# A change to a kernel

A Trainium2 kernel in Tile. Each change is traced through the code before it is run; then its result is given, and at the end why.

## The inputs

From the reference program:

~~~python
D_MODEL = 2048
BATCH = 1
SEQ = 512
DEPTH = 1
GRID_W = 64
CTX_LEN = 256
EPS = 1e-6
NEG_INF = -1e30
CONV_CH = D_MODEL // 4
CONV_K = 31
NA_HEADS = 16
NA_HD = D_MODEL // 32
NA_DIM = NA_HEADS * NA_HD
NA_KH_MAX = 8
NA_KW = 16
NA_QB = 16
NA_KB = 32
HG_HEADS = 4
HG_DK = D_MODEL // 16
HG_DV = HG_DK
HG_DIM = HG_HEADS * HG_DK
HG_CHUNK = 64
MIX_DIM = CONV_CH + NA_DIM + HG_DIM
OFF_NA = 2 * CONV_CH
OFF_HG = OFF_NA + 3 * NA_DIM
IN_DIM = OFF_HG + 5 * HG_DIM
N_GROUPS = 4
EXP_PER_GROUP = 8
N_EXPERTS = N_GROUPS * EXP_PER_GROUP
TOP_K = 2
D_EXPERT = D_MODEL // 4
MOE_BLOCK = 128
kernel_name = "hybrid_conv_natten_hgrn2_hmoe_dit"
_drawn_inputs = setup_inputs
def setup_inputs(seed: int = 0) -> dict:
    key = jax.random.key(seed)
    ks = jax.random.split(key, 26)
    f32 = jnp.float32
    D = D_MODEL
    inv = D ** -0.5
    def nrm(k, shape, s):
        return jax.random.normal(k, shape, f32) * s
    return {
        "x": nrm(ks[0], (BATCH, SEQ, D), 1.0),
        "c": nrm(ks[1], (BATCH, D), 1.0),
        "ctx": nrm(ks[2], (BATCH, CTX_LEN, D), 1.0),
        "c_ctx": nrm(ks[3], (D,), 1.0),
        "w_ada": nrm(ks[4], (DEPTH, D, 6 * D), 0.5 * inv),
        "b_ada": nrm(ks[5], (DEPTH, 6 * D), 0.02),
        "g_mix": 1.0 + nrm(ks[6], (DEPTH, D), 0.02),
        "g_ffn": 1.0 + nrm(ks[7], (DEPTH, D), 0.02),
        "w_in": nrm(ks[8], (DEPTH, D, IN_DIM), inv),
        "conv_w": nrm(ks[9], (DEPTH, CONV_K, CONV_CH), CONV_K ** -0.5),
        "conv_b": nrm(ks[10], (DEPTH, CONV_CH), 0.02),
        "conv_ln_g": 1.0 + nrm(ks[11], (DEPTH, CONV_CH), 0.02),
        "conv_ln_b": nrm(ks[12], (DEPTH, CONV_CH), 0.02),
        "na_rpb": nrm(ks[13], (DEPTH, NA_HEADS, 2 * NA_KH_MAX - 1, 2 * NA_KW - 1), 0.1),
        "hgrn_lb": nrm(ks[14], (DEPTH, 2, HG_DIM), 0.5),
        "hgrn_norm_g": 1.0 + nrm(ks[15], (DEPTH, HG_DIM), 0.02),
        "w_out": nrm(ks[16], (DEPTH, MIX_DIM, D), MIX_DIM ** -0.5),
        "w_router_group": nrm(ks[17], (DEPTH, D, N_GROUPS), inv),
        "b_router_group": nrm(ks[18], (DEPTH, N_GROUPS), 0.01),
        "w_router_expert": nrm(ks[19], (DEPTH, D, N_EXPERTS), inv),
        "b_router_expert": nrm(ks[20], (DEPTH, N_EXPERTS), 0.01),
        "w_exp_gate": nrm(ks[21], (DEPTH, N_EXPERTS, D, D_EXPERT), inv),
        "w_exp_up": nrm(ks[22], (DEPTH, N_EXPERTS, D, D_EXPERT), inv),
        "w_exp_down": nrm(ks[23], (DEPTH, N_EXPERTS, D_EXPERT, D), D_EXPERT ** -0.5),
        "g_final": 1.0 + nrm(ks[24], (D,), 0.02),
    }
def setup_inputs(seed=0):
    import zlib
    import numpy as np
    out = dict(_drawn_inputs(seed))
    spreads = {}
    factors = {'ctx': 2.679,
     'b_ada': 2.992,
     'g_mix': 8.0,
     'g_ffn': 4.912,
     'conv_b': 33.758,
     'conv_ln_g': 24.355,
     'conv_ln_b': 23.146,
     'na_rpb': 8.0,
     'hgrn_norm_g': 8.0,
     'b_router_group': 7.736,
     'b_router_expert': 8.0,
     'g_final': 8.318}
    for name, (base, spread) in spreads.items():
        noise = np.random.default_rng([zlib.crc32(name.encode()), seed]).standard_normal(out[name].shape)
        drawn = base * np.exp(spread * noise) if base else spread * noise
        out[name] = jnp.asarray(drawn.astype(out[name].dtype))
    for name, factor in factors.items():
        out[name] = (out[name] * factor).astype(out[name].dtype)
    return out
~~~

## The kernel

This version passes the check below. Parts that the changes do not touch are left out, as marked.

~~~python
from collections import deque
from contextlib import ExitStack
import concourse.bass as bass
import concourse.tile as tile
from concourse import mybir
from concourse._compat import with_exitstack
F32 = mybir.dt.float32
F32R = mybir.dt.float32r
BF16 = mybir.dt.bfloat16
U8 = mybir.dt.uint8
AF = mybir.ActivationFunctionType
ALU = mybir.AluOpType
AX = mybir.AxisListType
PSUM = bass.MemoryType.PSUM
P = 128
D = 2048
KT = D // P
T = 512
L = 256
# ... lines 20 to 24 left out
NE = 32
NL = 4 + NE
# ... lines 27 to 38 left out
STEPS = (0, 3, 3, 2, 2, 1, 1, 1, 1, 1, 1, 0, 0)
# ... lines 40 to 44 left out
def hybrid_block_kernel(ctx: ExitStack, tc: tile.TileContext, I, out):
# ... lines 46 to 48 left out
    const = ctx.enter_context(tc.tile_pool(name="const", bufs=1))
# ... lines 50 to 52 left out
    def bank(name):
        return psum.tile([P, 512], F32, name=name, tag="bg")
    s_work, s_x = (ctx.enter_context(ExitStack()) for _ in range(2))
    slab = ctx.enter_context(tc.tile_pool(name="slab", bufs=1))
    work = s_work.enter_context(tc.tile_pool(name="work", bufs=1))
    xpool = s_x.enter_context(tc.tile_pool(name="xpool", bufs=1, side="right"))
    vec = work.tile([P, I["vec"].shape[1]], F32, name="vec")
    nc.sync.dma_start(vec, I["vec"])
    cf = const.tile([P, 256], F32, name="cf")
    nc.sync.dma_start(cf, I["cf"])
    onesc = work.tile([P, P], F32, name="onesc")
    nc.gpsimd.memset(onesc, 1.0 / 512)
    ident = cf[:, 0:128]
# ... lines 66 to 79 left out
    mods = const.tile([P, 6, KT, 2], F32, name="mods")
# ... lines 81 to 98 left out
    def split(w, n=512, scale=None):
        wh, wl = split_tiles(n)
        if scale:
            nc.scalar.mul(wh, w, scale)
            nc.vector.scalar_tensor_tensor(wl, w, scale, wh.bitcast(F32), op0=ALU.mult, op1=ALU.subtract)
        else:
            nc.scalar.copy(wh, w)
            nc.vector.tensor_sub(wl, w, wh.bitcast(F32))
        return wh, wl
    cs = work.tile([P, KT, 32], F32, name="cs", tag="bias", bufs=2)
    nc.gpsimd.memset(cs, 0.0)
    nc.vector.tensor_copy(cs[:, :, 0:2], sc)
    xs = []
    for k in range(KT):
        x_t = t2(f"x{k}")
        nc.sync.dma_start(x_t, I["xT"][k])
        xs.append(x_t)
    seq = deque()
# ... lines 117 to 119 left out
    def head_load():
        n, k, q = seq.popleft()
        if n == "st":
            w = raw("w_st")
            nc.sync.dma_start(w[:, 0:384], I["w_st"][k, q])
        else:
# ... lines 126 to 131 left out
            nc.sync.dma_start(w, I["w_ada1"][k, :, 2 * q:2 * q + 2])
        here[n, k, q] = w
    def head_get(*key):
        while seq and (len(here) < AHEAD or key not in here):
            head_load()
        return here.pop(key)
    ss = bank("ss")
    for k in range(KT):
        sq = t2("sq")
        nc.scalar.activation(sq, xs[k], AF.Square)
        if k % 4 == 0:
            acc0 = sq
        else:
            nc.vector.tensor_add(acc0, acc0, sq)
# ... lines 146 to 149 left out
    def head_mm(k, q, acc):
        w = head_get("ada", k, q)
        for i in range(2):
            kt = 2 * q + i
            g = kt % 4
            nc.tensor.matmul(acc[32 * g:32 * g + 32, 0:256], cs[:, kt, :], w[:, 256 * i:256 * i + 256],
                             start=kt < 4, stop=kt >= KT - 4, tile_position=(0, 32 * g))
    def head_mods(k, a_s):
        pm = bank("pm")
# ... lines 159 to 162 left out
        nc.vector.tensor_scalar(mods[:, 1, k, :], pm[:, 2:4], b_ada[:, k:k + 1], None, op0=ALU.add)
        nc.vector.tensor_scalar(mods[:, 0, k, :], t, g_mix[:, k:k + 1], None, op0=ALU.mult)
    def modulated(k):
        x_t, a, b = xs[k], mods[:, 0, k, 0:1], mods[:, 1, k, 0:1]
        nc.scalar.activation(xh[:, k, 0:T], x_t, AF.Identity, bias=b, scale=a)
# ... lines 168 to 177 left out
    def start_products(k):
        units_ = []
        for u in range(NSTART):
            if k == 0:
                ps0[u] = (mmbank if u < 4 else bank)(f"p_start{u}")
            wh, wl = wst[k, u // 3]
            sl = slice(128 * (u % 3), 128 * (u % 3) + 128)
            units_.append((ps0[u], wh[:, sl], wl[:, sl]))
# ... lines 186 to 191 left out
    def run(q, n):
        for _ in range(min(n, len(q))):
            q.popleft()()
# ... lines 195 to 200 left out
    def head_rows(k):
        acc = bank("acc")
        for q in range(8):
            head_mm(k, q, acc)
        a_s = t1("a_s")
        nc.scalar.copy(a_s, acc[:, 0:256])
        return a_s
    def head_tile(k):
        nc.vector.tensor_mul(xs[k], xs[k], rstd)
        for half in range(2):
            wst[k, half] = split(head_get("st", k, half)[:, 0:384], 384)
# ... lines 212 to 221 left out
    def context():
        acc = None
        for j, x_t in enumerate(xcs):
            sq = t2("sq", shape=[P, 2, L])
            nc.scalar.activation(sq, x_t, AF.Square)
            if j:
                nc.gpsimd.tensor_tensor(acc, acc, sq, op=ALU.add)
            else:
                acc = sq
# ... lines 231 to 234 left out
        ssc = bank("ssc")
        for j in range(2):
            nc.tensor.matmul(ssc[:, 0:L], ones, acc[:, j], start=j == 0, stop=j == 1)
# ... lines 238 to 245 left out
        rows = r[:, None, :].to_broadcast([P, 2, L])
        for j in range(LEAD + 8):
            if j < 8:
                nc.gpsimd.tensor_tensor(xcs[j], xcs[j], rows, op=ALU.mult)
            j -= LEAD
            if j < 0:
                continue
            for i in range(2):
                k, x_t = 2 * j + i, xcs[j][:, i]
                nc.scalar.activation(x_t, x_t, AF.Identity, bias=mods[:, 1, k, 1:2], scale=mods[:, 0, k, 1:2])
            h, l = (t[:, 2 * j:2 * j + 2, T:S] for t in (xh, xl))
            nc.scalar.copy(h, xcs[j])
# ... lines 258 to 261 left out
    for v in range(3):
        m = t1("cm")
        nc.sync.dma_start(m, I["cmask"][:, v])
        nc.gpsimd.tensor_copy(cmask[:, v], m)
    for v in range(0, 8, 4):
        m = t2("lm", shape=[P, 4, P])
        nc.sync.dma_start(m, I["lmask"][:, v:v + 4])
# ... lines 269 to 274 left out
    taps = deque()
    stages = deque()
    mod_ops, late_ops = deque(), deque()
    def step(n=1):
        cost, rest = 0.0, []
        for _ in range(n):
            while stages:
                try:
                    y = next(stages[0])
                    cost += y if isinstance(y, float) else LEVEL if callable(y) else STEP
                    if callable(y):
                        rest.append(y)
                    break
                except StopIteration:
                    stages.popleft()
        return cost, rest
    def rest_of_mods():
        loads = deque()
        def load(j, kt):
            w = raw("w_ada2")
            nc.sync.dma_start(w, I["w_ada2"][j, :, kt])
            loads.append(w)
# ... lines 297 to 299 left out
        def one(j, kt):
# ... lines 301 to 304 left out
            if kt == 0:
                accs[j] = t2("m_acc") if j < 12 else ob["pool"].tile([P, 512], F32, name="m_acc", tag="m_acc", bufs=2)
                nc.vector.tensor_scalar(accs[j], loads.popleft(), s, None, op0=ALU.mult)
            else:
                nc.vector.scalar_tensor_tensor(accs[j], loads.popleft(), s, accs[j],
                                               op0=ALU.mult, op1=ALU.add)
        def total(j):
            a = accs.pop(j)
            sums = bank("sums")
            for i in range(4):
                nc.tensor.matmul(sums[32 * i:32 * i + 32, 0:128], ones[:, 0:32], a[:, cc(i)], start=True, stop=True,
                                 tile_position=(0, 32 * i))
            rows = t1("rows", shape=[P, 128]) if j < 12 else ob["pool"].tile([P, 128], F32, name="rows", tag="rows")
            nc.scalar.copy(rows, sums[:, 0:128])
            yield
            pm = bank("pm")
            nc.tensor.matmul(pm[:, 0:4], rows, strips if j < 12 else lastc[:, 2 * KT:], start=True, stop=True)
            cols = small("cols", 4) if j < 12 else ob["pool"].tile([P, 4], F32, name="cols", tag="cols")
            nc.scalar.copy(cols, pm[:, 0:4])
            yield
            which, k0 = j // 4, 4 * (j % 4)
            m = mods[:, 2 + which, k0:k0 + 4, 0]
# ... lines 327 to 334 left out
        mod_ops.append(first)
        sums = None
        for j, kt in seq:
            ops = mod_ops if j < 12 else late_ops
            ops.append(lambda j=j, kt=kt: one(j, kt))
            if j % 12 and kt in SUMS:
                ops.append(sums)
# ... lines 342 to 345 left out
    def conv_in(j, pa_, pg):
        hp = t2("hp")
        nc.scalar.activation(hp, pg, AF.Sigmoid)
        nc.vector.tensor_mul(hp, pa_, hp)
        mix[j] = t2(f"mix{j}")
        def tap(k):
# ... lines 352 to 355 left out
            o, i = slice(max(0, -d), T - max(0, d)), slice(max(0, d), T - max(0, -d))
            nc.vector.scalar_tensor_tensor(mix[j][:, o], hp[:, i], conv_w[:, j, k:k + 1], mix[j][:, o],
                                           op0=ALU.mult, op1=ALU.add)
        for k in [CK // 2] + [k for k in range(CK) if k != CK // 2]:
            taps.append(lambda k=k: tap(k))
    def conv_norm(calm):
# ... lines 362 to 366 left out
        pmu, mu = bank("mu"), t2("cmu")
        nc.tensor.matmul(pmu, onesc, tot, start=True, stop=True)
        nc.scalar.copy(mu, pmu)
        yield
        sqs = []
        for j in range(4):
            nc.vector.tensor_tensor(mix[j], mix[j], mu, op=ALU.subtract)
            sqs.append(t2("csq"))
            nc.scalar.activation(sqs[j], mix[j], AF.Square)
            yield
        for j in range(3):
            nc.gpsimd.tensor_tensor(sqs[0], sqs[0], sqs[j + 1], op=ALU.add)
        yield
        yield
        var = bank("var")
        nc.tensor.matmul(var, onesc, sqs[0], start=True, stop=True)
        v, r = t2("rs_v"), t2("rs_r")
        nc.scalar.copy(v, var)
# ... lines 385 to 395 left out
        while not calm():
            yield
        for j in range(4):
            nc.scalar.activation(mix[j], mix[j], AF.Silu, bias=ln_b[:, j:j + 1], scale=ln_g[:, j:j + 1])
    def chunks(t):
        return t.rearrange("p (c t) -> p c t", t=P)
    def cc(c):
        return slice(128 * c, 128 * c + 128)
# ... lines 404 to 421 left out
    def copy_in(ps):
        v, vc = t2("iv"), t1("ivc")
        nc.scalar.copy(v, ps[0])
        nc.scalar.copy(vc, ps[1][:, 0:L])
# ... lines 426 to 430 left out
    def hgrn(h, z, vals, q, g):
# ... lines 432 to 436 left out
        A = t2("A")
# ... lines 438 to 462 left out
        def products(b, keys, queries, other=0):
            for c in range(4):
                for j in range(2):
                    s_, t_ = 128 * c + 64 * j, 128 * c + 64 * (j ^ other)
                    nc.tensor.matmul(b[64 * j:64 * j + 64, t_:t_ + 64], keys[:, s_:s_ + 64], queries[:, t_:t_ + 64],
                                     start=True, stop=True, tile_position=(0, 64 * j))
        def quarter(t, j, i):
            return t[64 * j:64 * j + 64, :, 64 * i:64 * i + 64]
        def take(b, l):
            for j in range(2):
                if l == 6:
                    nc.scalar.copy(quarter(chunks(A), j, 1 - j), quarter(chunks(b), j, 1 - j))
                    continue
                mk = quarter(lmask, j, j)[:, l:l + 1].to_broadcast([64, 4, 64])
                to, new = quarter(chunks(A), j, j), quarter(chunks(b), j, j)
                if l == 0:
                    nc.vector.tensor_tensor(to, new, mk, op=ALU.mult)
                else:
                    nc.vector.copy_predicated(to, mk, new)
        def level_mm(l):
            b = lv[l] = bank("lv")
# ... lines 484 to 486 left out
        b0, b1 = bank("vt0"), bank("vt1")
        for c in range(4):
            nc.tensor.transpose(b0[:, cc(c)], iv[:, cc(c)], ident)
        for c in range(2):
            nc.tensor.transpose(b1[:, cc(c)], ivc[:, cc(c)], ident)
        yield level(0)
        v, vc = t2("vtok"), t1("vtokc")
        nc.scalar.copy(v, b0)
        nc.scalar.copy(vc, b1[:, 0:L])
# ... lines 496 to 512 left out
        bt = [bank("kt0"), bank("kt1"), bank("ktc")]
        ktl = [t2("ktl0"), t2("ktl1"), t2("ktlc")]
        for d in range(2):
            for c in order[d][:3]:
                nc.tensor.transpose(bt[d][:, cc(c)], kh[d][:, cc(c)], ident)
            for c in range(2):
                nc.tensor.transpose(bt[2][:, cc(2 * d + c)], z[d][2][:, cc(c)], ident)
        yield
        nc.scalar.copy(ktl[0][:, 0:384], bt[0][:, 0:384])
        nc.vector.tensor_copy(ktl[1][:, 128:512], bt[1][:, 128:512])
        nc.scalar.copy(ktl[2], bt[2])
        pd = bank("pdiag")
        products(pd, ks[0], q)
        yield
        take(pd, 7)
        ps = bank("ps")
# ... lines 529 to 531 left out
        S_ = []
        for d in range(2):
            S_.append(work.tile([P, P], F32, name="S0", tag="st", bufs=4))
            nc.vector.tensor_copy(S_[d], ps[:, cc(d)])
        yield
        o = bank("o")
        for n in range(4):
            if n < 3:
                ps = bank("ps")
# ... lines 541 to 557 left out
        sq = t2("osq")
        nc.scalar.activation(sq, o, AF.Square)
        yield
        ms = bank("ms")
        nc.tensor.matmul(ms, ones, sq, start=True, stop=True)
# ... lines 563 to 578 left out
    def bias_of(h):
        run_ = t1("run", shape=[P, RUN])
        src = I["rpb"]
# ... lines 582 to 585 left out
        B = work.tile([P, 4, 256], F32, name="bias", tag="bias", bufs=2)
# ... lines 587 to 594 left out
    HALF = (slice(0, 64), slice(64, 128))
    def keys_in(ps):
        kx = [work.tile([P, S], F32R, name="kx", tag="kx", bufs=4) for _ in range(2)]
        kl, klc = t2("kl", F32R), t1("klc", F32R)
        for h, hs in enumerate(HALF):
            nc.scalar.copy(units(kx[h][hs, 0:T]), by_unit(ps[0][hs]))
            nc.scalar.copy(kx[h][hs, T:S], ps[1][hs, 0:L])
            nc.vector.tensor_tensor(units(kl[hs]), by_unit(ps[0][hs]), units(kx[h][hs, 0:T].bitcast(F32)), op=ALU.subtract)
            nc.vector.tensor_tensor(klc[hs], ps[1][hs, 0:L], kx[h][hs, T:S].bitcast(F32), op=ALU.subtract)
        for h, hs in enumerate(HALF):
            nc.gpsimd.dma_start(kx[h][HALF[1 - h], 0:T], kl[hs])
            nc.gpsimd.dma_start(kx[h][HALF[1 - h], T:S], klc[hs])
        return kx
    def values_in(ps):
        t, c = t2("vT"), t1("vC")
        nc.scalar.copy(units(t), by_unit(ps[0]))
        nc.scalar.copy(c, ps[1][:, 0:L])
        return t, c
    def queries_in(ps):
        qx = [t2(f"qx{h}", F32R) for h in range(2)]
        ql = t2("ql", F32R)
        for h, hs in enumerate(HALF):
            nc.scalar.copy(units(qx[h][hs]), by_unit(ps[0][hs]))
            nc.gpsimd.dma_start(qx[h][HALF[1 - h]], qx[h][hs])
            nc.vector.tensor_tensor(units(ql[hs]), by_unit(ps[0][hs]), units(qx[h][hs].bitcast(F32)), op=ALU.subtract)
        return qx, ql
    def attention(p, kx, vv, qq):
        vT, vC = vv
        b = [bank(f"vt{i}") for i in range(3)]
        srcs = [vT[:, 64 * u:64 * u + 128] for u in range(7)] + [vC[:, 0:128], vC[:, 128:256]]
        for i, s_ in enumerate(srcs):
            nc.tensor.transpose(b[i // 4][:, cc(i % 4)], s_, ident)
        bias = [bias_of(2 * p + h) for h in range(2)]
# ... lines 628 to 630 left out
        nc.scalar.copy(vb_, b[1])
        nc.vector.tensor_copy(vx, b[2][:, 0:128])
        vtile = [(va_, vb_, vx)[i // 4][:, cc(i % 4)] for i in range(9)]
        while "q" not in qq:
# ... lines 635 to 640 left out
        for n in range(7):
            j = n - 3
            if j >= 0:
                if o is None:
                    o = bank("o")
                for t in range(4):
                    vt = vtile[U0[j] + 2 * t] if t < 2 else vtile[5 + t]
                    for h, hs in enumerate(HALF):
                        nc.tensor.matmul(o[hs, cc(j)], vt[:, hs], ptS[j, h][:, cc(t)], start=t == 0, stop=t == 3,
                                         tile_position=(0, 64 * h))
            j = n - 1
            if 0 <= j < 4:
                for h in range(2):
                    rs = small("rs")
                    nc.vector.reciprocal(rs, sums[j, h])
                    nc.scalar.mul(sS[j, h], sS[j, h], rs)
            if n < 4:
                u = 64 * U0[n]
                scs = [bank("sc") for _ in HALF]
                for h in range(2):
                    nc.tensor.matmul(scs[h], qx[h][:, cc(n)], pair_of(kx[h], u, T), start=True, stop=False)
                for h, hs in enumerate(HALF):
                    nc.tensor.matmul(scs[h], ql[hs, cc(n)], pair_of(kx[h][hs], u, T), start=False, stop=True)
                for h, s_ps in enumerate(scs):
# ... lines 665 to 667 left out
                    nc.vector.tensor_tensor_reduce(s_.rearrange("p (a b) -> p a b", a=2),
                                                   s_ps.rearrange("p (a b) -> p a b", a=2),
                                                   pair_of(bias[h], 256 * v, 768), -1.0, 3.0e38,
                                                   op0=ALU.add, op1=ALU.min, accum_out=nm)
                    nc.scalar.activation(s_, s_, AF.Exp, bias=nm, scale=-1.0, accum_out=sm)
                    sums[n, h] = sm
            j = n - 2
            if 0 <= j < 4:
                for h in range(2):
                    pt = bank("pt")
                    for t in range(4):
                        nc.tensor.transpose(pt[:, cc(t)], sS[j, h][:, cc(t)], ident)
                    x = ptS[j, h] = t2("pts")
                    if h:
                        nc.scalar.copy(x, pt)
                    else:
                        nc.vector.tensor_copy(x, pt)
# ... lines 685 to 689 left out
    jobs = deque()
    got = {}
    count = {"conv": 0, "h": 0, "p": 0}
    def finish(n, ps):
# ... lines 694 to 706 left out
        elif n == "v":
            got["qq"] = {}
            stages.append(attention(count["p"], got["k"], values_in(ps), got["qq"]))
# ... lines 710 to 712 left out
        if all(m in got for m in HEAD):
            zf, zb, i, q, g = (got.pop(m) for m in HEAD)
            stages.append(hgrn(count["h"], (zf, zb), i, q, g))
            count["h"] += 1
    ticks = deque()
    def add_tick(load, mm, scale=None):
        ticks.append((load, mm, scale))
    state = {}
    def in_unit(u):
        n = order[u][0]
        both = n in BOTH
        for q in range(KT // 4):
            def load(w, q=q):
                nc.sync.dma_start(w, I["w_in"][u - NSTART, :, 4 * q:4 * q + 4])
            def mm(wh, wl, q=q):
# ... lines 728 to 731 left out
                for i in range(4):
                    kt = 4 * q + i
                    for p, sl in ((p0, slice(0, T)),) + (((p1[:, 0:L], slice(T, S)),) if both else ()):
                        terms.append((p, wh[:, cc(i)], wl[:, cc(i)], xh[:, kt, sl], xl[:, kt, sl], kt == 0, kt == KT - 1))
                products(terms)
                if q == KT // 4 - 1:
                    ps = state["ps"]
                    jobs.append(lambda: finish(n, ps))
# ... lines 740 to 744 left out
    ob, pl = {}, {}
    TWO = (slice(0, NL), slice(64, 64 + NL))
    waiting = deque()
    def out_tile(dt, po):
        xt = ob["xt"].pop(dt)
        if dt == KT - 1:
            nc.scalar.copy(ob["logs"][0][TWO[0]], pl["log"][TWO[0]])
        nc.vector.scalar_tensor_tensor(xt, po, ga1[:, dt:dt + 1], xt, op0=ALU.mult, op1=ALU.add)
        yield
        if dt == 0:
            pl["log"] = bank("plog")
        pt = bank("xtr")
        for t in range(4):
            nc.tensor.transpose(pt[:, cc(t)], xt[:, cc(t)], ident)
        waiting.append((dt, xt))
        while waiting and (dt % 2 or dt == KT - 2):
            k, x_ = waiting.popleft()
            sl = TWO[k % 2]
# ... lines 763 to 784 stand in the diff
    banks = {}
    for dts in [range(4)] + [range(dt, dt + 1) for dt in range(4, KT - 4)] + [range(KT - 4, KT)]:
        for q in range(4):
            for dt in dts:
                def load(w, dt=dt, q=q):
                    nc.sync.dma_start(w, I["w_out"][dt, :, 4 * q:4 * q + 4])
                def mm(wh, wl, dt=dt, q=q):
                    if q == 0:
                        banks[dt] = mmbank("po")
                    po = banks[dt]
                    terms = []
                    for i in range(4):
                        m = MIX_ORDER[4 * q + i]
                        terms.append((po, wh[:, cc(i)], wl[:, cc(i)], mh[m], ml[m], q == 0 and i == 0, q == 3 and i == 3))
                    products(terms)
                    if q == 3:
                        jobs.append(lambda: stages.append(out_tile(dt, po)))
                add_tick(load, mm)
    loaded, parts = deque(), deque()
    pending = deque()
    def refill(n):
        while len(loaded) < n and pending:
            w = raw("w")
            pending.popleft()(w)
            loaded.append(w)
    def tick(beside):
        refill(3)
        if not parts:
            parts.append(split(loaded.popleft(), scale=ticks[0][2]))
            refill(3)
        load, mm, _ = ticks.popleft()
        if loaded:
            nxt = loaded.popleft()
            later = lambda: parts.append(split(nxt, scale=ticks[0][2]))
        else:
            later = lambda: None
        wh, wl = parts.popleft()
# ... lines 822 to 825 left out
    for l, _, _ in ticks:
        pending.append(l)
    refill(3)
    parts.append(split(loaded.popleft()))
    xcs = []
    for k in range(0, KT, 2):
        xcs.append(t2(f"xc{k}", shape=[P, 2, L]))
        nc.sync.dma_start(xcs[-1], I["cT"][:, k:k + 2])
# ... lines 834 to 839 left out
    def beside_in(i, n):
# ... lines 841 to 843 left out
        if n:
            cost += JOB.get(order[NSTART + (i - 1) // 4][0], 0.0)
# ... lines 846 to 858 left out
        if not taps and normed[0] is None and count["conv"] == 4 and i > 20:
            normed[0] = conv_norm(lambda: calm[0])
        elif normed[0] and i % 2 == 0:
            calm[0] = order[NSTART + i // 4][0] == "q" and i % 4 == 2
            next(normed[0], None)
    for i in range(n_in):
        tick(lambda n: beside_in(i, n))
    s_x.close()
    xres = ctx.enter_context(tc.tile_pool(name="xres", bufs=1, side="right"))
    xr = xres.tile([P, 4, D], F32, name="xr", tag="x")
    mixs = ctx.enter_context(tc.tile_pool(name="mixs", bufs=1, side="right"))
# ... lines 870 to 875 stand in the diff
            if n % 4 == 0:
                halves[q] = [four(2 * q + j, "mx", F32R) for j in range(2)]
            mh[m], ml[m] = (t[:, n % 4] for t in halves[q])
            nc.scalar.copy(mh[m], mix[m])
            (nc.gpsimd if 4 <= n < 15 else nc.vector).tensor_tensor(ml[m], mix[m], mh[m].bitcast(F32), op=ALU.subtract)
    def open_out():
        s_work.close()
        kp = ob["keep"] = ctx.enter_context(tc.tile_pool(name="keep", bufs=1))
        iota = ob["iota"] = kp.tile([P, 516], F32, name="iota")
        nc.sync.dma_start(iota, I["iota"])
        ob["ga2b"] = kp.tile([P, D], F32, name="ga2b")
        ob["g_fin"] = kp.tile([P, KT], F32, name="g_fin")
        nc.sync.dma_start(ob["g_fin"], I["g_fin"])
        ob["s_w"] = ctx.enter_context(ExitStack())
        ob["wpool"] = ob["s_w"].enter_context(tc.tile_pool(name="wpool", bufs=NW))
# ... lines 891 to 894 left out
        ob["ssq"] = p.tile([P, 4, KT], F32, name="ssq")
# ... lines 896 to 898 left out
        nc.sync.dma_start(wr, I["w_r"])
        tri = p.tile([P, P], F32, name="tri32")
        nc.sync.dma_start(tri, I["tri"])
        nc.gpsimd.tensor_copy(ob["tri"][:, 0], tri)
        ob["rev"] = p.tile([P, NL], F32, name="rev")
        nc.sync.dma_start(ob["rev"], I["rev"])
        br = p.tile([P, NL], F32, name="br")
        nc.sync.dma_start(br, I["b_r"].to_broadcast([P, NL]))
        wrs = ob["wrs"] = p.tile([P, KT, NL], F32, name="wrs")
        nc.gpsimd.tensor_tensor(wrs, wr, A2[:, :, None].to_broadcast([P, KT, NL]), op=ALU.mult)
        nc.gpsimd.tensor_tensor(wr, wr, B2[:, :, None].to_broadcast([P, KT, NL]), op=ALU.mult)
        def constant():
            ws = p.tile([P, NL], F32, name="ws")
            nc.vector.tensor_reduce(ws, wr.rearrange("p k n -> p n k"), axis=AX.X, op=ALU.add)
            yield
            pcn = bank("pcn")
            nc.tensor.matmul(pcn[:, 0:NL], ones, ws, start=True, stop=True)
# ... lines 916 to 936 stand in the diff
                add("w2", e, 0, 4, 512 * c, 256)
                for k in (0, 2):
                    add("w2", e, k, 2, 512 * c + 256, 256)
    total = len(wseq)
    wtiles, used = deque(), []
    places = deque(["w"] * NW + list(range(8)))
    until = {p: total for p in range(8)}
    until[0] = 24 + 8
    for c in range(4):
        until[1 + c] = 20 + 2 * c
    def load_weights(n=1000):
        while places and wseq and n:
            n -= 1
            at = places.popleft()
            if at not in until or total - len(wseq) < until[at]:
                nk, c, v = wseq.popleft()
                if at == "w":
                    w = ob["wpool"].tile([P, 4, 512], F32, name="w", tag="w")
                elif at == "m":
# ... lines 956 to 972 stand in the diff
            step(1)
            run(mod_ops, len(mod_ops))
            if i == 11:
                step(1000)
            split_mix(*SPLITS.get(i, ()))
            if i == 11:
                open_out()
        else:
            if i == 12:
                for dt in range(4):
                    load_xt(dt)
# ... lines 984 to 994 left out
            if i == n_out - 2:
# ... lines 996 to 999 left out
                nc.gpsimd.tensor_tensor(adder, ident[:, TWO[0]], ident[:, TWO[1]], op=ALU.add)
                ob["logs"] = logs, adder
    while taps:
# ... lines 1003 to 1012 left out
    def rsqrt4(sums, new):
        v, r = new("q_v"), new("q_r")
# ... lines 1015 to 1018 left out
    def token_parts(n, engine=nc.vector):
        c, t = n // 4, n % 4
        x_ = xr[:, t, 512 * c:512 * c + 512]
# ... lines 1022 to 1025 left out
        else:
            h, l = (slab.tile([P, 512], F32R, name="part", tag="raw", bufs=6) for _ in range(2))
        nc.scalar.copy(h, x_)
        engine.tensor_tensor(l, x_, h.bitcast(F32), op=ALU.subtract)
        return h, l
    logs, adder = ob["logs"]
    plt = bank("plt")
    for t in range(4):
        nc.tensor.matmul(plt[:, NL * t:NL * t + NL], logs[:, cc(t)], adder, start=t == 0, stop=t == 3)
    rst = keep.tile([P, 4], F32, name="rst")
    s4 = tiny("s4", [4])
    nc.vector.tensor_reduce(s4, ob["ssq"], axis=AX.X, op=ALU.add)
    rsqrt_newton(rst, *rsqrt4(s4, lambda n: tiny(n, [4])))
    table(AF.Exp)
    held = [mmbank("held") for _ in range(4)]
    ga2_ = tiny("ga2", [KT])
    def gate_rows(a, b):
        if a:
            nc.scalar.copy(ga2_[:, a:b], ga2[:, a:b])
        for k in range(a, b):
            nc.tensor.matmul(held[k // 4][:, cc(k % 4)], (ga2_ if a else ga2)[:, k:k + 1].to_broadcast([P, P]), ident,
# ... lines 1047 to 1050 left out
    for n in range(3):
        first_parts.append(token_parts(n, nc.gpsimd))
# ... lines 1053 to 1062 left out
    nc.vector.tensor_tensor(lg, plt[:, 0:4 * NL].rearrange("p (t n) -> p t n", t=4), bc(rst, NL), op=ALU.mult)
# ... lines 1064 to 1074 left out
    oh1, gh = tiny("oh1", [4, NE], pool=keep), tiny("gh", [4, 4], pool=keep)
    nc.vector.tensor_tensor(by_group(oh1), by_group(w[:, :, 4:]), over(wm), op=ALU.is_equal)
    nc.vector.tensor_tensor(gh, w[:, :, 0:4], bc(gm, 4), op=ALU.is_equal)
    rem = tiny("rem", [4, NE])
# ... lines 1079 to 1086 left out
    for q in range(2):
        nc.scalar.copy(ga2b[:, 512 * q:512 * q + 512], held[q])
    oh2 = tiny("oh2", [4, NE], pool=keep)
# ... lines 1090 to 1093 left out
    both, take = tiny("both", [4, NE]), tiny("take", [4, NE], BF16)
    nc.vector.tensor_tensor(both, oh1, oh2, op=ALU.add)
    nc.vector.tensor_tensor(by_group(take), by_group(both), over(gh), op=ALU.mult)
    pp = bank("pp")
    nc.tensor.matmul(pp[:, 0:4 * NE], ob["tri"][:, 0], take.rearrange("p t e -> p (t e)"), start=True, stop=False)
    for b in range(3):
        nc.tensor.matmul(pp[:, NE * (b + 1):4 * NE].rearrange("p (t e) -> p t e", e=NE), ob["tri"][:, 1],
                         take[:, b:b + 1].to_broadcast([P, 3 - b, NE]), start=False, stop=b == 2)
    place = keep.tile([P, 4, NE], F32, name="place")
    nc.vector.scalar_tensor_tensor(place, pp[:, 0:4 * NE].rearrange("p (t e) -> p t e", t=4), 1.0, take,
                                   op0=ALU.add, op1=ALU.mult)
    aux = keep.tile([P, 4, 1 + NE], F32, name="aux")
# ... lines 1106 to 1118 left out
    moe = s_moe.enter_context(tc.tile_pool(name="moe", bufs=1))
    places.append("m")
    turn = deque([held[0], held[1]])
    def prod():
        turn.rotate()
        return turn[0]
    def gather(g):
# ... lines 1126 to 1130 left out
        hs = []
        if g == 1:
            ob["parts"] = four(0, "parts", F32R)
        parts_ = deque(first_parts if g == 0 else [token_parts(0), token_parts(1)])
        yield oh, hs
        pgs = held[2:]
        for n in range(16):
            c, t = n // 4, n % 4
            if t == 0:
                if g == 0:
                    pgs = [bank("pg"), bank("pg")]
                pg = [pgs[i // 2][:, 256 * (i % 2):256 * (i % 2) + 256] for i in range(4)]
            if g == 0 and n < 13:
                parts_.append(token_parts(n + 3))
            now = parts_.popleft()
            for i in range(4):
                for m, y in enumerate(now):
                    nc.tensor.matmul(pg[i], y[:, cc(i)], oh[:, t], start=t == 0 and m == 0 and i % 2 == 0,
                                     stop=t == 3 and m == 1 and i % 2 == 1)
            if g and n < 14:
                parts_.append(token_parts(n + 2))
            if n == 3:
                pr = bank("pr")
                for b in range(4):
                    nc.tensor.matmul(pr[:, 0:256], rst[:, b:b + 1].to_broadcast([P, P]), oh[:, b].bitcast(F32),
                                     start=b == 0, stop=b == 3)
                norm = moe.tile([P, 256], F32, name="norm", tag="norm", bufs=1)
                nc.scalar.copy(norm, pr[:, 0:256])
            if t == 3:
# ... lines 1160 to 1171 stand in the diff
    def gather_next(g):
        nonlocal coming, slots
        coming = gather(g)
        slots = next(coming)
        steps(STEPS[0])
    def steps(n):
# ... lines 1178 to 1195 stand in the diff
        sl = 64 * (e % 4)
        gu = []
        for name in ("w1", "w3"):
            acc = prod()
# ... lines 1200 to 1212 stand in the diff
                if name == "w3" and ahead:
                    steps(STEPS[1 + c])
            gu.append(acc)
            if name == "w1":
                a = raw("act")
                nc.scalar.activation(a, acc, AF.Silu)
                if last:
                    table(AF.Sqrt)
                pa_ = bank("pa")
                for t in range(4):
                    nc.tensor.matmul(pa_[:, 0:1 + NE], oh[:, t, sl:sl + 128].bitcast(F32), aux[:, t],
                                     start=t == 0, stop=t == 3)
                tw = moe.tile([P, 2], F32, name="tw", tag="tw", bufs=2)
                nc.vector.tensor_copy(tw[:, 0:1], pa_[:, 0:1])
                for j in range(2):
                    nc.vector.tensor_copy(tw[64 * j:64 * j + 64, 1:2], pa_[64 * j:64 * j + 64, 1 + e + j:2 + e + j])
                if ahead:
                    gather_next(e // 4 + 1)
# ... lines 1231 to 1236 stand in the diff
        for f in range(4):
# ... lines 1238 to 1243 stand in the diff
            for f in range(4):
                if w is None or f - f0 == w.shape[2]:
                    w, f0 = next_w(), f
                for j in range(2):
                    nc.tensor.matmul(pd[64 * j:64 * j + 64, 0:n], at[:, 128 * f + 64 * j:128 * f + 64 * j + 64],
                                     w[:, j, f - f0], start=f == 0, stop=f == 3, tile_position=(0, 64 * j))
            return pd[:, 0:n]
        def scaled(pd, c, o, n):
# ... lines 1252 to 1266 stand in the diff
            pd = down(c, o, n)
            ys = scaled(pd, c, o, n)
            wh, wl = split_tiles(512)
            nc.scalar.copy(wh[:, 0:n], ys)
            before((0,))
            nc.vector.tensor_sub(wl[:, 0:n], ys, wh[:, 0:n].bitcast(F32))
            before((1, 2, 3))
            before = lambda ts, a=(c, o, n, (wh, wl)): combine(oht, *a, True, ts)
            if c == 0:
                gain(2, 4)
        before(range(4))
        gain(0, 2)
    gf = held
    def gain(a, b):
        for k in range(4 * a, 4 * b):
            nc.tensor.matmul(gf[k // 4][:, cc(k % 4)], ob["g_fin"][:, k:k + 1].to_broadcast([P, P]), ident, start=True, stop=True)
# ... lines 1283 to 1285 left out
    def overflow():
        far = raw("far", [P, 4, NE])
# ... lines 1288 to 1291 left out
        pn = bank("pn")
        nc.tensor.transpose(pn[0:1, 0:P], any_p, ident)
# ... lines 1294 to 1297 left out
    def gate():
        for q in (2, 3):
            nc.scalar.copy(ga2b[:, 512 * q:512 * q + 512], held[q])
    late += [gate, weights]
    ovf = overflow()
    for g in range(NE // 4):
# ... lines 1304 to 1313 left out
    final()
    s_order.close()
    s_moe.close()
    ob["s_w"].close()
    s_ov = ctx.enter_context(ExitStack())
    ov = s_ov.enter_context(tc.tile_pool(name="ov", bufs=1))
    def big(shape, name):
        return ov.tile([P] + shape, F32, name=name, tag="big", bufs=2)
    with tc.If(flag > 0):
        far = ov.tile([P, 4, NE], F32, name="far")
        nc.vector.tensor_scalar(far, place, float(CAP), None, op0=ALU.is_gt)
        nc.vector.tensor_tensor(far, far, aux[:, :, 1:], op=ALU.mult)
# ... lines 1326 to 1332 stand in the diff
                nc.scalar.activation(hT[:, k, cc(t)], pt[:, 0:P], AF.Identity, bias=B2[:, k:k + 1], scale=A2[:, k:k + 1])
        ce = ov.tile([P, 1], F32, name="ce")
        nc.vector.memset(ce, 0.0)
        with tc.For_i(0, NE, 1) as e:
            here_ = ov.tile([P, NE], F32, name="here")
            nc.vector.tensor_scalar(here_, iota[:, 0:NE], ce, None, op0=ALU.is_equal)
            nc.vector.tensor_scalar(ce, ce, 1.0, None, op0=ALU.add)
            pick = ov.tile([P, 4, NE], F32, name="pick")
            nc.vector.tensor_tensor(pick, far, here_[:, None, :].to_broadcast([P, 4, NE]), op=ALU.mult)
            we = ov.tile([P, 4], F32, name="we")
            nc.vector.tensor_reduce(we, pick, axis=AX.X, op=ALU.add)
            acts = [raw(f"oa{t}") for t in range(4)]
            for f in range(4):
                ws = []
                for src in (I["w1"], I["w3"]):
                    w = big([KT, P], "ow")
                    nc.sync.dma_start(w, src[bass.ds(e, 1)].rearrange("o (k p) n -> p (o k) n", p=P)[:, :, cc(f)])
                    ws.append(w)
                for t in range(4):
                    pb = bank("og")
                    for n, w in enumerate(ws):
# ... lines 1354 to 1358 left out
            for t in range(4):
                pt = bank("ot")
                for f in range(4):
                    nc.tensor.transpose(pt[:, cc(f)], acts[t][:, cc(f)], ident)
                nc.vector.tensor_copy(acts[t], pt)
            for c in range(4):
                w = big([4, 512], "ow2")
                nc.sync.dma_start(w, I["w2"][bass.ds(e, 1)].rearrange("o (k p) n -> p (o k) n", p=P)
                                  [:, :, 512 * c:512 * c + 512])
                for t in range(4):
                    pd = bank("od")
                    for f in range(4):
                        nc.tensor.matmul(pd, acts[t][:, cc(f)], w[:, f], start=f == 0, stop=f == 3)
                    z = raw("oz")
                    nc.vector.scalar_tensor_tensor(z, pd, we[:, t:t + 1], ga2b[:, 512 * c:512 * c + 512],
                                                   op0=ALU.mult, op1=ALU.mult)
                    x_ = xf[c][:, t]
                    nc.vector.tensor_tensor(x_, x_, z, op=ALU.add)
        for t in range(4):
            for c in range(4):
                square(t, c, xf[c][:, t])
# ... lines 1380 to 1383 left out
    for t in range(4):
        o_ = last.tile([P, D], F32, name="o", tag="o")
        for c in range(4):
            sl = slice(512 * c, 512 * c + 512)
            nc.vector.scalar_tensor_tensor(o_[:, sl], xf[c][:, t], fin[:, 3, t:t + 1], gf[c], op0=ALU.mult, op1=ALU.mult)
            if t < 2 or c % 2:
                sl = slice(512 * (c if t < 2 else c - 1), 512 * c + 512)
                nc.sync.dma_start(out[0, 128 * t:128 * t + 128, sl], o_[:, sl])
# ... lines 1392 to 1419 left out
def layout(i):
# ... lines 1421 to 1440 left out
    w = i["w_in"][0].reshape(KT, P, 52, P)[:, :, [c for _, c in order]]
# ... lines 1442 to 1446 left out
    r["w1"], r["w3"], r["w2"] = i["w_exp_gate"][0], i["w_exp_up"][0], i["w_exp_down"][0]
# ... lines 1448 to 1479 left out
~~~

## The check

Each version is built for the chip and then run in the instruction-level simulator with its race detector on. The run must end, and the outputs must be finite and agree with the reference within bounds. A version can fail by a data race, a semaphore race, a deadlock, NaN or inf, wrong values, a read of memory that it has not written, or a refusal by the build. The simulator fills memory that was never written with NaN and refuses most reads of bytes that still belong to an earlier tile. Tile gives a tile its slot at its first write; tiles of one tag take their slots in the order in which the code first writes them, while other ready work may be reordered; a deadlock over slots is found when the kernel is built.

## Change 1, to the kernel above

~~~diff
--- before.py
+++ after.py
@@ -763,22 +763,26 @@
             nc.tensor.matmul(pl["log"][sl], ob["wrs"][:, k], x_, start=k < 2, stop=k >= KT - 2,
                              tile_position=(0, sl.start))
         if dt == KT - 1:
-            rows = pt.rearrange("p (t d) -> p t d", t=4)
+            rows, to = pt.rearrange("p (t q i) -> p t i q", t=4, i=4), spread(dt)
             sqs = [ob["pool"].tile([P, P], F32, name="sq", tag="sq", bufs=4) for _ in range(4)]
             for t in (0, 1):
                 nc.scalar.activation(sqs[t], pt[:, cc(t)], AF.Square, accum_out=ob["ssq"][:, t, dt:dt + 1])
-            nc.vector.tensor_copy(xr[:, 2:4, cc(dt)], rows[:, 2:4])
             for t in (2, 3):
-                x_ = xr[:, t, cc(dt)]
-                nc.vector.tensor_tensor_reduce(sqs[t], x_, x_, 1.0, 0.0, op0=ALU.mult, op1=ALU.add,
+                nc.vector.tensor_copy(to[:, t], rows[:, t])
+            for t in (2, 3):
+                x_ = to[:, t]
+                nc.vector.tensor_tensor_reduce(sqs[t].rearrange("p (i q) -> p i q", i=4), x_, x_, 1.0, 0.0, op0=ALU.mult, op1=ALU.add,
                                                accum_out=ob["ssq"][:, t, dt:dt + 1])
             nc.scalar.copy(ob["logs"][0][TWO[1]], pl["log"][TWO[1]])
-            nc.scalar.copy(xr[:, 0:2, cc(dt)], rows[:, 0:2])
+            for t in (0, 1):
+                nc.scalar.copy(to[:, t], rows[:, t])
             return
-        nc.scalar.copy(xr[:, :, cc(dt)], pt.rearrange("p (t d) -> p t d", t=4))
+        for t in range(4):
+            nc.scalar.copy(spread(dt)[:, t], pt[:, cc(t)].rearrange("p (q i) -> p i q", i=4))
         for t in range(4):
             sq = ob["pool"].tile([P, P], F32, name="sq", tag="sq", bufs=4)
-            nc.scalar.activation(sq, xr[:, t, cc(dt)], AF.Square, accum_out=ob["ssq"][:, t, dt:dt + 1])
+            nc.scalar.activation(sq.rearrange("p (i q) -> p i q", i=4), spread(dt)[:, t], AF.Square,
+                                 accum_out=ob["ssq"][:, t, dt:dt + 1])
             if t == 1:
                 yield
         yield
@@ -870,6 +874,11 @@
     ga1, B2, A2, ga2 = (mods[:, i, :, 0] for i in (2, 3, 4, 5))
     def four(which, name, dtype=F32):
         return mixs.tile([P, 4, 512], dtype, name=name, tag=f"m{which}")
+    def spread(dt):
+        c, m = dt // 4, dt % 4
+        return xr[:, :, 512 * c:512 * c + 512].rearrange("p t (i m q) -> p t m i q", i=4, m=4)[:, :, m]
+    def in_order(x):
+        return x.rearrange("p (i q) -> p q i", i=4)
     def split_mix(*at):
         for n in at:
             q, m = n // 4, MIX_ORDER[n]
@@ -916,21 +925,35 @@
             nc.vector.tensor_tensor(cl, pcn[:, 0:NL], br, op=ALU.add)
             yield
         ob["constant"] = constant()
+        pq = bank("pq")
+        for m in range(4):
+            for i in range(4):
+                nc.tensor.matmul(pq[32 * m:32 * m + 32, 0:2 * KT].rearrange("p (w g i) -> p w g i", w=2, i=4)[:, :, :, i],
+                                 ident[:, i::4], mods[:, 3:5, m::4, 0], start=True, stop=True, tile_position=(0, 32 * m))
+        nc.vector.tensor_copy(mods[:, 3:5, :, 1], pq[:, 0:2 * KT].rearrange("p (w k) -> p w k", w=2))
     def load_xt(dt):
         xt = ob["xt"][dt] = ob["pool"].tile([P, T], F32, name="xt", tag="xt", bufs=6)
         nc.sync.dma_start(xt, I["xT"][dt])
     def rows(t, k, n):
-        return t[:, 0:2 * k * n // 512].rearrange("p a (b n) -> p (a b) n", n=n).rearrange("p (e k) n -> p e k n", e=2)
+        return t.rearrange("p a b -> p (a b)")[:, 0:2 * k * n].rearrange("p (e k n) -> p e k n", e=2, n=n)
     wseq = deque()
     def add(name, e, k, nk, o, n):
         v = I[name][e:e + 2].rearrange("e (k p) n -> p e k n", p=P)
         wseq.append((nk, n, v[:, :, k:k + nk, o:o + n]))
+    def add_run(name, e, c):
+        wseq.append((0, 0, I[name][e, 512 * c:512 * c + 512].rearrange("(p k) n -> p k n", p=P)))
     for e in range(0, NE, 2):
         for name in ("w1", "w3"):
-            for k in range(0, KT, 2):
-                add(name, e, k, 2, 0, 512)
+            for c in range(4):
+                for j in range(2):
+                    add_run(name, e + j, c)
+        if e < NE - 2:
+            for c in (0, 2):
+                for k in range(4):
+                    add("w2", e, k, 1, 512 * c, 1024)
+            continue
         for c in range(4):
-            if e < NE - 2 or c < 3:
+            if c < 3:
                 for k in (0, 2):
                     add("w2", e, k, 2, 512 * c, 512)
             else:
@@ -956,17 +979,23 @@
                     w = moe.tile([P, 4, 512], F32, name="wm", tag="wm")
                 else:
                     w = four(at, "w")
-                w = rows(w, nk, c)
-                for j in range(2):
-                    nc.sync.dma_start(w[:, j], v[:, j])
+                if nk:
+                    w = rows(w, nk, c)
+                    for j in range(2):
+                        nc.sync.dma_start(w[:, j], v[:, j])
+                else:
+                    nc.sync.dma_start(w, v)
                 wtiles.append((w, at))
-    def next_w():
+    def next_w(n=1):
         places.extend(used)
         used.clear()
         load_weights()
-        w, at = wtiles.popleft()
-        used.append(at)
-        return w
+        ws = []
+        for _ in range(n):
+            w, at = wtiles.popleft()
+            used.append(at)
+            ws.append(w)
+        return ws if n > 1 else ws[0]
     def beside_out(i, n):
         run(jobs, n)
         if i < 12:
@@ -1160,12 +1189,12 @@
                 for i in range(4):
                     k = 4 * c + i
                     h = moe.tile([P, 256], F32, name="hg", tag="hg", bufs=16)
-                    nc.vector.scalar_tensor_tensor(h, pg[i], A2[:, k:k + 1], norm, op0=ALU.mult, op1=ALU.mult)
-                    nc.scalar.activation(h, h, AF.Identity, bias=B2[:, k:k + 1])
+                    nc.vector.scalar_tensor_tensor(h, pg[i], mods[:, 4, k, 1:2], norm, op0=ALU.mult, op1=ALU.mult)
+                    nc.scalar.activation(h, h, AF.Identity, bias=mods[:, 3, k, 1:2])
                     hs.append(h)
             yield
     xf = {}
-    late = deque()
+    late, fill, begun = deque(), deque(), set()
     fs = keep.tile([P, 4, 5], F32, name="fs")
     def square(t, i, x):
         nc.scalar.activation(raw("fsq")[:, 0:x.shape[1]], x, AF.Square, accum_out=fs[:, t, i:i + 1])
@@ -1178,18 +1207,26 @@
         for _ in range(n):
             next(coming)
     def combine(oht, c, o, n, hl, last=False, ts=range(4)):
-        x = xf.get(c)
-        if x is None:
-            x = xr[:, :, 512 * c:512 * c + 512]
+        if c not in xf:
             xf[c] = four(1 + c, "xf")
         for t in ts:
             pc = bank("pc")
             for m, y in enumerate(hl):
                 nc.tensor.matmul(pc[:, 0:n], oht[:, cc(t)], y[:, 0:n], start=m == 0, stop=m == 1)
             x_ = xf[c][:, t, o:o + n]
-            nc.vector.tensor_tensor(x_, pc[:, 0:n], x[:, t, o:o + n], op=ALU.add)
+            if (c, t) not in begun:
+                begun.add((c, t))
+                natural = lambda y: y.rearrange("p (q i) -> p q i", i=4)
+                nc.vector.tensor_tensor(natural(x_), natural(pc), in_order(xr[:, t, 512 * c:512 * c + 512]), op=ALU.add)
+            else:
+                nc.vector.tensor_tensor(x_, pc[:, 0:n], x_, op=ALU.add)
             if last:
                 square(t, c + o // 256, x_)
+    def filler(ts):
+        if fill:
+            fill[0](ts)
+            if 3 in ts:
+                fill.popleft()
     def expert_pair(e, oh, hs):
         last = e == NE - 2
         ahead = e % 4 == 2 and not last
@@ -1200,13 +1237,12 @@
             for c in range(4):
                 if name == "w1" and e == 0:
                     steps(FIRST[c])
+                ws = next_w(2)
                 for k in range(4 * c, 4 * c + 4):
-                    if k % 2 == 0:
-                        w = next_w()
                     for j in range(2):
-                        nc.tensor.matmul(acc[64 * j:64 * j + 64], hs[k][:, sl + 64 * j:sl + 64 * j + 64], w[:, j, k % 2],
+                        nc.tensor.matmul(acc[64 * j:64 * j + 64], hs[k][:, sl + 64 * j:sl + 64 * j + 64], ws[j][:, k % 4],
                                          start=k == 0, stop=k == KT - 1, tile_position=(0, 64 * j))
-                while late:
+                if late:
                     late.popleft()()
                 if name == "w1" and e and e % 4 == 0:
                     steps(STEPS[10 + c] if c < 3 else 0)
@@ -1231,6 +1267,7 @@
                 oht = slab.tile([P, T], F32R, name="oht", tag="raw", bufs=6)
                 nc.vector.tensor_scalar(oht, iota[:, 0:512], tw[:, 0:1], None, op0=ALU.is_equal)
         nc.vector.tensor_mul(a, gu[1], a)
+        filler((0, 1))
         if ahead:
             steps(STEPS[5])
         pt = bank("pt")
@@ -1238,6 +1275,7 @@
             nc.tensor.transpose(pt[:, cc(f)], a[:, cc(f)], ident)
         at = slab.tile([P, 512], F32, name="at", tag="raw", bufs=6)
         nc.scalar.copy(at, pt)
+        filler((2, 3))
         def down(c, o, n):
             pd = prod()
             w, nk = None, 0
@@ -1252,15 +1290,28 @@
             ys = raw("ys")[:, 0:n]
             nc.vector.scalar_tensor_tensor(ys, pd, tw[:, 1:2], ga2b[:, 512 * c + o:512 * c + o + n], op0=ALU.mult, op1=ALU.mult)
             return ys
+        def down_two(c0):
+            pds = [prod(), prod()] if not c0 else [bank("pd"), bank("pd")]
+            for f in range(4):
+                w = next_w()
+                for pd, cs in zip(pds, (slice(0, 512), slice(512, 1024))):
+                    for j in range(2):
+                        nc.tensor.matmul(pd[64 * j:64 * j + 64], at[:, 128 * f + 64 * j:128 * f + 64 * j + 64],
+                                         w[:, j, 0, cs], start=f == 0, stop=f == 3, tile_position=(0, 64 * j))
+            return pds
         if not last:
-            for c in range(4):
-                pd = down(c, 0, 512)
+            for c0 in (0, 2):
+                pds = down_two(c0)
                 if ahead:
-                    steps(STEPS[6 + c])
+                    steps(STEPS[6 + c0] + STEPS[7 + c0])
                 while late:
                     late.popleft()()
-                hl = split(scaled(pd, c, 0, 512))
-                late.append(lambda ts=range(4), c=c, hl=hl: combine(oht, c, 0, 512, hl, ts=ts))
+                for c, pd in zip((c0, c0 + 1), pds):
+                    hl = split(scaled(pd, c, 0, 512))
+                    if c < 3:
+                        late.append(lambda c=c, hl=hl: combine(oht, c, 0, 512, hl))
+                    else:
+                        fill.append(lambda ts, hl=hl: combine(oht, 3, 0, 512, hl, ts=ts))
             return
         before = lambda ts: None
         for c, o, n in ((0, 0, 512), (1, 0, 512), (2, 0, 512), (3, 0, 256), (3, 256, 256)):
@@ -1326,7 +1377,9 @@
         hT = ov.tile([P, KT, T], F32, name="hT")
         for t in range(4):
             y = big([D], "y")
-            nc.scalar.mul(y, xr[:, t], rst[:, t:t + 1])
+            for c in range(4):
+                sl = slice(512 * c, 512 * c + 512)
+                nc.scalar.mul(y[:, sl].rearrange("p (q i) -> p q i", i=4), in_order(xr[:, t, sl]), rst[:, t:t + 1])
             for k in range(KT):
                 pt = bank("ot")
                 nc.tensor.transpose(pt[:, 0:P], y[:, cc(k)], ident)
~~~

### Trace

1. Hunks in order.
- `out_tile`: `xr` writes go through `spread(dt)`; bank `pt`, tiles `sq`, and `ssq`.
- `spread`, `in_order`: two views of `xr`.
- `open_out`: 16 matmuls into new bank `pq` (tag bg), then a copy to `mods[:, 3:5, :, 1]`.
- `rows`, `add_run`, `wseq`: weight tile views and DMA shapes for w1, w3 and w2.
- `load_weights`, `next_w(n)`: a plain-tile branch and multi-pop; tags w, wm, m0..m7.
- `gather`: scale and bias come from the `mods` column 1.
- `late`/`fill`/`begun`, `combine`, `filler`: order and first-touch of `xf`.
- `expert_pair`: `next_w(2)`, one `late` per c, fillers, `down_two` using held banks 0 and 1 or two bg banks.
- Overflow block: `y` is read back in order.

2. Does the feature permutation agree everywhere? `add_run` takes rows `512c + 4p + k` to partition p, index k. The product pairs `hs[4c+k]` with `ws[j][:, k % 4]`, so `hs[4c+i]` must hold feature 512c+4p+i at partition p. `hs` comes from `pg[i]`, whose stationary is `y[:, cc(i)]`, so `xr` position 128i+p of chunk c must hold that feature. In `spread`, position (i m q) is 128i+32m+q, so p=32m+q. The source `pt[:, cc(t)].rearrange("p (q i) -> p i q", i=4)` is d=4q+i in tile dt=4c+m: feature 512c+128m+4q+i = 512c+4(32m+q)+i. These agree: dt=0 gives position 0 ← feature 0 and position 128 ← feature 1; dt=6 (c=1, m=2), q=5, i=3 gives position 384+64+5 ← feature 512+256+23 = 512+4·69+3; dt=15 fills m=3 of chunk 3. All sixteen dt cover each chunk, so no byte of `xr` stays unwritten.

3. Last tile, dt=15. `rows` is `p t i q` and `to` is `p t i q`; `to[:, t]` and `rows[:, t]` are both [128,4,32]. The reduce reads `to[:, t]` for t=2,3 after the copies that write them; its output view of `sqs[t]` is [128,4,32]. For t=0,1 the squares come from `pt`, an order-free sum. All fp32, one PSUM input per Vector instruction. Closed.

4. Are the permuted scale and bias right? `ident[:, i::4]` has 32 columns, column q picking partition 4q+i. Output partition 32m+q, column (w,g,i), receives `mods[4q+i, 3+w, 4g+m, 0]`: feature 512g+128m+4q+i. Consumer k=4g+i at partition p=32m+q wants 512g+4p+i. Equal. Index 3 is B2 and 4 is A2, as `(2, 3, 4, 5)` orders them, and `gather` reads 4 as scale, 3 as bias.

5. Do the sixteen `start=True` matmuls into one bank destroy each other? The Trainium skill's PSUM page says a first matmul clears only the bits of its bank and quadrants, not the data. Each writes its own 8 stepped columns in its own quadrant and nothing accumulates later, so every value stays. Four i by two w by four g covers columns 0..31, four m cover the partitions. Output start partition 32m agrees with `tile_position=(0, 32 * m)`, the form `head_mm` also uses. The copy reads only those 32 columns.

6. Are A2 and B2 complete there? `open_out` runs at i=11 after `run(mod_ops, len(mod_ops))` and `step(1000)`. Sections j<12 are `which` 0..2, mods 2..4; only mods 5 is late. `wrs` in the same function already reads A2. `ident` lies in `const`, which `s_work.close()` does not touch. Closed.

7. Weight tile counts. Per normal pair: w1 4·2=8, w3 8, w2 2·4=8, sum 24. The `until` constants 24+8 and 20+2c assumed 24 as well. Sizes: a run is 4·512=2048 elements; w2 is 2·1·1024=2048; the last pair's are 2·2·512=2048, 2·4·256=2048 and 2·2·256=1024. A [4,512] tile holds 2048. `rows` yields [P,2,1,1024], and `w[:, j, 0, cs]` is 512 wide. Closed.

8. Could an `xf` slot collide with a weight load on tag m1..m4? Place 1+c takes loads only with index below 20, 22, 24, 26. In pair 0, w1 and w3 consume 0..15, `down_two(0)` 16..19, `down_two(2)` 20..23; then `while late` runs combine 0 and 1 with 24 consumed, at least 20 and 22. Combine 2 runs in pair 2 after `next_w(2)`, 26 consumed, at least 24. Combine 3 runs in `filler((0, 1))`, after 40, at least 26. Every such load is popped, and its matmuls written, before the `xf` write. Place 0: `four(0, "parts")` is reached after w1 of pair 2, 32 consumed, the limit 32. Closed.

9. `next_w(2)` recycles `used` first; the two tiles in `used` had their matmuls written in the previous c. In `down_two` both pd halves use `w` before the next call. It needs two tiles in `wtiles` at once; the eight m places alone supply more early on, later places 5..7 plus w and wm remain. No short pop.

10. `late` as `if` rather than `while`: does something read too early? At e=0, `gate` pops at c=0 and `weights` at c=1, both before the `pa_` matmul that reads `aux` and before `ga2b` is read. `gate` reads held 2 and 3; held 2 and 3 are next written by gather 1, in pair 2. For e≥2 only combine 2 is there, popped at c=0. The body of `weights` is left out; its place is still within w1 of pair 0.

11. Do deferred tiles exhaust slots? Two `hl` pairs may now live together instead of one; the slot count of `split_tiles` is in left-out lines, yet `head_tile` already keeps two splits in `wst[k, 0]` and `wst[k, 1]` for one k, so two fit. Combines 0 and 1 are written before splits 2 and 3; 2 and 3 before the next pair's first. Tag raw, 6 slots: previous `oht`, `act`, new `oht`, `at` make four when `at` is written; gathers from group 1 use `parts`. `ys` adds transient ones after the previous `oht` is finished. No cycle.

12. PSUM. `down_two(0)` takes held 0 and 1, whose w1 and w3 results were read by the Silu and `tensor_mul(a, gu[1], a)`; these are whole tiles, ordered by dependency. `down_two(2)` holds two bg banks while eight `pc` tiles rotate. `kt0`, `kt1`, `ktc` elsewhere hold three bg banks at once, so at least one remains for `pc`; each `pc` is freed by its own add, which does not wait on the pd reads. The gather steps there only need held 2 and 3. Steps: 2 and 2 replace four of 1, the same total.

13. `combine` first touch: all n=512 at pair 0's tiles; `natural(x_)`, `natural(pc)` and `in_order(...)` are [128,128,4], output 4q+i from xr position 128i+q, feature 4q+i. `begun` is per (c, t), so filler's split ts works; `xf[3]` is made at ts (0,1) and kept. Filler with 3 in ts pops; pair 30 empties `fill` before its last combines. `oht` is a cell of each call. The overflow `y` uses the same inverse, with natural A2, B2 and weights.

14. Forecast: no fault was met. The riskiest access is the new permuted `hs` against `add_run` weights; it closes by `"p t (i m q) -> p t m i q"` with `ident[:, i::4]` giving one and the same feature order. What remains is in left-out slot counts and the builder's handling of the stepped slices.

Verdict before the run: it passes the check (chance of passing: 88 in 100).

### Result

The version passed the check. It also gave the right result on a Trainium2 chip.

## Why change 1 passed

A near version read memory that it had not written, or went out of bounds:

~~~text
RuntimeError: Attempt to read data for sbuf tensor xf_13023 (id: 2322) accessed memory that's potentially conflicting with
  - w_12608 (line 876, id: 2265)
~~~

From that version to this one:

~~~diff
--- before.py
+++ after.py
@@ -1195,5 +1195,5 @@
             yield
     xf = {}
-    late, fill = deque(), deque()
+    late, fill, begun = deque(), deque(), set()
     fs = keep.tile([P, 4, 5], F32, name="fs")
     def square(t, i, x):
@@ -1208,6 +1208,5 @@
             next(coming)
     def combine(oht, c, o, n, hl, last=False, ts=range(4)):
-        new = c not in xf
-        if new:
+        if c not in xf:
             xf[c] = four(1 + c, "xf")
         for t in ts:
@@ -1216,5 +1215,6 @@
                 nc.tensor.matmul(pc[:, 0:n], oht[:, cc(t)], y[:, 0:n], start=m == 0, stop=m == 1)
             x_ = xf[c][:, t, o:o + n]
-            if new:
+            if (c, t) not in begun:
+                begun.add((c, t))
                 natural = lambda y: y.rearrange("p (q i) -> p q i", i=4)
                 nc.vector.tensor_tensor(natural(x_), natural(pc), in_order(xr[:, t, 512 * c:512 * c + 512]), op=ALU.add)
~~~

The easiest place to break was the first touch of `xf[3]`. The combine of c = 3 is queued on `fill` and runs as two calls, `filler((0, 1))` and `filler((2, 3))`; c = 0, 1 and 2 are first combined with all four t in one call. The near version asked `new = c not in xf` once per call. Its first call allocated `xf[3]` and initialised t = 0 and 1 from `xr`. Its second found c already in `xf`, so t = 2 and 3 took the accumulating branch and read `x_` before anything had written it. `four(1 + c, "xf")` gives that tile tag m4, which earlier held streamed weights. The message fits exactly: a read of `xf_13023` conflicting with `w_12608`. It does not name c or t; c = 3 is likely because only that first combine is split.

The passing version tests `(c, t) not in begun` and adds each pair as it initialises it. Every quarter is thus first written as `pc` plus `in_order(xr…)`, and read back only afterwards. The deciding rule, that bytes still belonging to an earlier tile may not be read, comes from the message and the stated check. The simulator and the chip both gave the right result; no chip run of the near version is shown.

The trace in hindsight. Step 13 decided the case: "`begun` is per (c, t), so filler's split ts works". Step 8 supplies the other half, the weight loads that held tags m1 to m4; its recounted thresholds hold (24 against 20 and 22, 26 against 24, 40 against 26). Step 14 ranked the feature permutation as riskiest, while the near run broke at first touch. Step 11 rested on left-out slot counts, step 9 on the left-out `NW`, step 10 on the left-out body of `weights`, and step 6 on left-out lines that finish the modulation. The pass settles those doubts for this build, as well as the builder's acceptance of the stepped slices.

To carry over. When an accumulation into a reused tile is split into several calls, check that the first-touch test is kept per piece written, not per tile: allocating the tile in one call does not initialise the pieces of the next.
